# A change to a kernel

A Trainium2 kernel in Tile. Each change is traced through the code before it is run; then its result is given, and at the end why.

## The inputs

From the reference program:

~~~python
D_MODEL = 2048
BATCH = 1
SEQ = 256
DEPTH = 2
N_EVEN = (DEPTH + 1) // 2
N_ODD = DEPTH // 2
EPS = 1e-6
A_HEADS = 8
A_QK_DIM = 64
A_V_DIM = 2 * A_QK_DIM
A_QK_WIDTH = A_HEADS * 2 * A_QK_DIM
A_WIDTH = A_HEADS * A_V_DIM
ROPE_THETA = 500000.0
ROPE_DIM = A_QK_DIM // 4
Q_BLOCK = 128
B_GROUPS = 8
B_GROUP_DIM = 128
B_WIDTH = B_GROUPS * B_GROUP_DIM
B_CHUNK = 128
EVEN_IN = 2 * A_QK_WIDTH + A_WIDTH + 2 * B_WIDTH
EVEN_OUT = A_WIDTH + B_WIDTH
C_EXPAND = 128
C_HEADS = D_MODEL // C_EXPAND
C_DK = C_EXPAND
C_DV = D_MODEL // C_HEADS
C_WIDTH = C_HEADS * C_DK
C_CHUNK = 64
ODD_IN = 5 * C_WIDTH
FFN_HIDDEN = ((8 * D_MODEL // 3 + 255) // 256) * 256
kernel_name = "hybrid_diffattn_gmlp_hgrn2_encoder"
_first_inputs = setup_inputs
_narrow_inputs = setup_inputs
~~~

The reference program's inputs, by name, type and shape:

~~~text
x: float32 [1, 256, 2048]
mix_norm: float32 [2, 2048]
even_w_in: float32 [1, 2048, 5120]
even_w_out: float32 [1, 2048, 2048]
diff_lq1: float32 [1, 64]
diff_lk1: float32 [1, 64]
diff_lq2: float32 [1, 64]
diff_lk2: float32 [1, 64]
diff_subln: float32 [1, 128]
gmlp_ln_g: float32 [1, 1024]
gmlp_ln_b: float32 [1, 1024]
gmlp_w_s: float32 [1, 8, 128, 128]
gmlp_b_s: float32 [1, 8, 128]
hgrn_w_in: float32 [1, 2048, 10240]
hgrn_w_out: float32 [1, 2048, 2048]
hgrn_lower_bounds: float32 [2, 2, 2048]
hgrn_g_norm: float32 [1, 2048]
ffn_norm: float32 [2, 2048]
ffn_w_gate: float32 [2, 2048, 5632]
ffn_w_up: float32 [2, 2048, 5632]
ffn_w_down: float32 [2, 5632, 2048]
final_norm: float32 [2048]
~~~

## The kernel

This version passes the check below.

~~~python
import math
from contextlib import ExitStack
import numpy as np
import concourse.bass as bass
import concourse.tile as tile
from concourse import mybir
from concourse.masks import make_identity
from concourse._compat import with_exitstack
F32 = mybir.dt.float32
F32R = mybir.dt.float32r
U8 = mybir.dt.uint8
BF16 = mybir.dt.bfloat16
AF = mybir.ActivationFunctionType
ALU = mybir.AluOpType
AX = mybir.AxisListType
PSUM = bass.MemoryType.PSUM
P = 128
S = 256
D = 2048
NB = 512
KG = 4
HID = 5632
HEADS_A = 8
HEADS_C = 16
EPS = 1e-6
LAM_INIT = 0.8 - 0.6 * math.exp(-0.3 * 0)
GELU_C = math.sqrt(2.0 / math.pi)
LEVELS = (1, 2, 4, 8, 16, 32, 64)
SM_MIX, SM_FFN, SM_GN, SM_LB, SM_BS, SM_SUB, SM_COS, SM_SIN = 0, 32, 64, 80, 144, 152, 153, 169
SM_N = 185
def _ap(base, offset, dims):
    return bass.AP(base.tensor, base.offset + offset, [list(base.ap[0])] + [list(d) for d in dims])
AHEAD = 400
ALIGN = 128
WLO_BUFS = 2
class Lazy:
    def __init__(self, makers=()):
        self.makers = list(makers)
        self.made = []
    def get(self, i):
        while len(self.made) <= i:
            self.made.append(self.makers[len(self.made)]())
        return self.made[i]
class Groups:
    def __init__(self, halves):
        self.halves = halves
    def get(self, i):
        return self.halves.get(2 * i + 1)
@with_exitstack
def trunk(ctx: ExitStack, tc: tile.TileContext, ins, out):
    nc = tc.nc
    const = ctx.enter_context(tc.tile_pool(name="const", bufs=1))
    small = ctx.enter_context(tc.tile_pool(name="small", bufs=4))
    align = ctx.enter_context(tc.tile_pool(name="align", bufs=1))
    align.tile([P, ALIGN // 4], F32, name="pad")
    wpool = ctx.enter_context(tc.tile_pool(name="wpool", bufs=3))
    hpool = ctx.enter_context(tc.tile_pool(name="hpool", bufs=4))
    xpool = ctx.enter_context(tc.tile_pool(name="xpool", bufs=4))
    tmp = ctx.enter_context(tc.tile_pool(name="tmp", bufs=3))
    psum = {}
    psum_scope = ExitStack()
    def banks(name, **counts):
        psum_scope.close()
        psum.clear()
        for tag, n in counts.items():
            psum[tag] = psum_scope.enter_context(
                tc.tile_pool(name=f"ps_{tag}_{name}", bufs=n, space=PSUM, reuse_waits="tile"))
    def bank(tag, shape, name):
        return psum[tag].tile(shape, F32, tag=tag, name=name)
    ctx.callback(lambda: psum_scope.close())
    banks("e", tr=2, sc=2, mm=4)
    sm = const.tile([P, SM_N], F32, name="sm")
    nc.scalar.dma_start(sm, ins["smalls"])
    ident = const.tile([P, P], F32, name="ident")
    make_identity(nc, ident)
    mhalf = const.tile([P, 4], F32, name="mhalf")
    nc.gpsimd.memset(mhalf, -0.5)
    warm = const.tile([P, 4], F32, name="warm")
    nc.scalar.activation(warm, mhalf, AF.Exp)
    marks = {}
    pieces = []
    def tick():
        while pieces:
            try:
                next(pieces[0])
                return
            except StopIteration:
                pieces.pop(0)
    def finish_pieces():
        while pieces:
            tick()
    def stream(w, nbs, kgs, xs, name, after=None, fine=False, by_block=False, ahead=True):
        pss = [[bank("mm", [P, NB], f"{name}{nb}_ps{b}") for b in range(2)] for nb in nbs]
        last = len(kgs) - 1
        held = []
        xs.get(0)
        for i, kg, nb, ps in [(i, kg, nb, ps) for i, kg in enumerate(kgs) for nb, ps in zip(nbs, pss)]:
            raw = wpool.tile([P, KG, NB], F32, tag="raw", name=f"{name}_raw{i}")
            whi = wpool.tile([P, KG, NB], F32R, tag="whi", name=f"{name}_whi{i}")
            wlo = wpool.tile([P, KG, NB], F32R, tag="wlo", name=f"{name}_wlo{i}", bufs=WLO_BUFS)
            step = 1 if fine and i == 0 else KG
            for k in range(0, KG, step):
                d = slice(k, k + step)
                nc.sync.dma_start(raw[:, d], w[nb, kg, :, d])
                with ExitStack() as order:
                    if not fine:
                        order.enter_context(tc.high_priority(offset=AHEAD))
                    elif i == 0 and k > 0:
                        order.enter_context(tc.issue_after(marks["act"]))
                        order.enter_context(tc.issue_after(marks["dve"]))
                    nc.scalar.copy(whi[:, d], raw[:, d])
                    nc.vector.tensor_tensor(wlo[:, d], raw[:, d], whi[:, d].bitcast(F32), op=ALU.subtract)
            if ahead and i < last:
                xs.get(i + 1)
            held.append((i, xs.get(i), whi, wlo))
            if by_block and i == last - 1:
                continue
            order = [(g, k, b) for g in held for k in range(KG) for b in range(2)]
            if by_block and i == last:
                order = [(g, k, b) for b in range(2) for g in held for k in range(KG)]
            held = []
            for n, ((j, (xh, xl), hi, lo), k, b) in enumerate(order):
                sl = slice(b * P, (b + 1) * P)
                first = j == 0 and k == 0
                end = j == last and k == KG - 1
                nc.tensor.matmul(ps[b], xh[:, k, sl], hi[:, k, :], start=first, stop=False)
                nc.tensor.matmul(ps[b], xh[:, k, sl], lo[:, k, :], start=False, stop=False)
                nc.tensor.matmul(ps[b], xl[:, k, sl], hi[:, k, :], start=False, stop=end)
                if n == KG - 1:
                    if after is not None:
                        after(nb, i, False)
                    tick()
            if after is not None:
                after(nb, i, True)
            tick()
        return pss
    def at_end(f):
        return lambda nb, i, end: f(i) if end else None
    def sumsq(t, ss, col, name):
        for b in range(2):
            junk = tmp.tile([P, NB], BF16, tag="junk", name=f"{name}_j{b}", bufs=2)
            nc.scalar.activation(junk, t[:, b, :], AF.Square, accum_out=ss[:, b, col:col + 1])
    def rsqrt(ms, n, name):
        r = small.tile([P, n], F32, tag="rstd", name=f"{name}_rstd")
        nc.gpsimd.tensor_tensor(r, ms, mhalf[:, :n], op=ALU.pow)
        return r
    def rsqrt_mean(total, n, width, name):
        ms = small.tile([P, width], F32, tag="ms", name=f"{name}_ms")
        nc.vector.tensor_scalar(ms, total, 1.0 / n, EPS, op0=ALU.mult, op1=ALU.add)
        return rsqrt(ms, width, name)
    def halves_T(src, pool, tag, name, gains=None):
        xt = []
        def half(h):
            if not xt:
                xt.append(pool.tile([P, 2, KG, S], F32R, tag=tag, name=f"{name}_x"))
            xh, xl = xt[0][:, 0], xt[0][:, 1]
            tp = bank("tr", [P, 2, S], f"{name}_tp{h}")
            for c in range(2):
                f0 = (h * 2 + c) * P
                for b in range(2):
                    nc.tensor.transpose(tp[:, c, b * P:(b + 1) * P], src[:, b, f0:f0 + P], ident)
            if gains is None:
                d = slice(h * 2, h * 2 + 2)
                nc.scalar.copy(xh[:, d, :], tp)
                nc.vector.tensor_tensor(xl[:, d, :], tp, xh[:, d, :].bitcast(F32), op=ALU.subtract)
            else:
                for c in range(2):
                    k = h * 2 + c
                    g = gains[k]
                    marks["act"] = nc.scalar.activation(xh[:, k, :], tp[:, c, :], AF.Copy, scale=g).ins
                    marks["dve"] = nc.vector.scalar_tensor_tensor(
                        out=xl[:, k, :], in0=tp[:, c, :], scalar=g, in1=xh[:, k, :].bitcast(F32),
                        op0=ALU.mult, op1=ALU.subtract).ins
            return xh, xl
        return [lambda: half(0), lambda: half(1)]
    def to_T(*args):
        a, b = halves_T(*args)
        a()
        return b()
    def gain_cols(base, nb):
        return [sm[:, base + nb * 4 + c:base + nb * 4 + c + 1] for c in range(4)]
    def mean_square(tiles, name):
        ss = small.tile([P, 2, 4], F32, tag="ss", name=f"{name}_ss")
        r = []
        def add(nb):
            sumsq(tiles[nb], ss, nb, f"{name}_{nb}")
            if nb == 3:
                tot = small.tile([P, 2], F32, tag="tot", name=f"{name}_tot")
                nc.vector.tensor_reduce(tot, ss, axis=AX.X, op=ALU.add)
                r.append(rsqrt_mean(tot, D, 2, name))
        return add, r
    h = []
    def norm(base, name, load=False):
        state = []
        def make(nb, half):
            if half == 0:
                if load:
                    t = hpool.tile([P, 2, NB], F32, tag="h", name=f"h{nb}")
                    for c in range(4) if nb == 0 else (slice(0, NB),):
                        f = slice(c * P, (c + 1) * P) if nb == 0 else c
                        q = nc.scalar if nb == 0 and c % 2 else nc.sync
                        q.dma_start(t[:, :, f], ins["x"][:, nb * NB + f.start:nb * NB + f.stop].rearrange("(b p) f -> p b f", p=P))
                    h.append(t)
                if nb == 0:
                    state.extend(mean_square(h, name))
                parts[nb] = halves_T(h[nb], xpool, "xT", f"{name}{nb}", gain_cols(base, nb))
            x = parts[nb][half]()
            if half == 1 and not load:
                state[0](nb)
            return x
        parts = {}
        xs = Lazy([lambda nb=nb, half=half: make(nb, half) for nb in range(4) for half in range(2)])
        def squares(nb, i, end):
            if not end:
                return
            with tc.issue_after(marks["act"]):
                state[0](i)
        return xs, lambda: state[1][0], squares
    ALLK = [0, 1, 2, 3]
    def residual(nb, pd):
        for b in range(2):
            nc.vector.tensor_tensor(h[nb][:, b, :], pd[b], h[nb][:, b, :], op=ALU.add)
    P1, P2, P3, P4, P5, P6, P7 = range(7)
    PAIRS = "NSNSNSNN"
    def gate_up(l, j, xs, combos, fx, name, plain, after):
        pattern = "N" * 8 if plain else PAIRS
        bk = [bank("mm", [P, NB], f"{name}_ps{i}") for i in range(4 if plain else 7)]
        uses = {"S": [P1, P2, P3, P6, P7, P4, P5], "N": [0, 1, 2, 3] if plain else [P2, P4, P5, P3]}
        seen, final = set(), {b: p for p in range(8) for b in uses[pattern[p]]}
        def product(b, p, x, w, end):
            (xh, xl), (hi, lo) = x, w
            nc.tensor.matmul(bk[b], xh, hi, start=b not in seen, stop=False)
            nc.tensor.matmul(bk[b], xh, lo, start=False, stop=False)
            nc.tensor.matmul(bk[b], xl, hi, start=False, stop=end and final[b] == p)
            seen.add(b)
        for p in range(8):
            raw = wpool.tile([P, 4, NB], F32, tag="raw", name=f"{name}_raw{p}")
            whi = wpool.tile([P, 4, NB], F32R, tag="whi", name=f"{name}_whi{p}")
            wlo = wpool.tile([P, 4, NB], F32R, tag="wlo", name=f"{name}_wlo{p}", bufs=WLO_BUFS)
            nc.sync.dma_start(raw, ins["w_gu"][l][j, p])
            fast = pattern[p] == "S"
            with tc.high_priority(offset=AHEAD):
                d = slice(0, 3 if fast else 4)
                nc.scalar.copy(whi[:, d], raw[:, d])
                if fast:
                    t = fx.tile([P, 4, NB], F32, tag="t", name=f"{name}_t{p}")
                    thi = fx.tile([P, 4, NB], F32R, tag="thi", name=f"{name}_thi{p}")
                    tlo = fx.tile([P, 4, NB], F32R, tag="tlo", name=f"{name}_tlo{p}")
                    nc.vector.tensor_tensor(t[:, 0:2], raw[:, 0:3:2], raw[:, 3:4].broadcast_to([P, 2, NB]), op=ALU.add)
                    nc.vector.tensor_tensor(t[:, 2], t[:, 0], raw[:, 2], op=ALU.add)
                    nc.vector.tensor_tensor(t[:, 3], t[:, 2], raw[:, 1], op=ALU.add)
                    nc.scalar.copy(thi, t)
                nc.vector.tensor_tensor(wlo[:, d], raw[:, d], whi[:, d].bitcast(F32), op=ALU.subtract)
                if fast:
                    nc.vector.tensor_tensor(tlo, t, thi.bitcast(F32), op=ALU.subtract)
            xs.get(min(p + 1, 7))
            xh, xl = xs.get(p)
            k0 = p % 2 * 2
            def x(c, b):
                s = slice(b * P, (b + 1) * P)
                return xh[:, k0 + c, s], xl[:, k0 + c, s]
            def w(i):
                return whi[:, i], wlo[:, i]
            if plain:
                for b, c, i in ((0, 0, 0), (0, 1, 1), (1, 0, 0), (1, 1, 1), (2, 0, 3), (2, 1, 2), (3, 0, 3), (3, 1, 2)):
                    product(b, p, x(c, b % 2), w(i), c == 1)
                    if (b, c) == (1, 1):
                        tick()
            elif fast:
                def sums(i):
                    return combos[p][0][:, i], combos[p][1][:, i]
                def tw(i):
                    return thi[:, i], tlo[:, i]
                product(P1, p, x(0, 0), w(0), True)
                product(P2, p, x(1, 0), w(1), True)
                product(P3, p, sums(2), w(2), True)
                product(P6, p, sums(1), tw(2), True)
                product(P7, p, sums(3), tw(1), True)
                product(P4, p, x(1, 1), tw(3), True)
                product(P5, p, sums(0), tw(0), True)
            else:
                for c in range(2):
                    product(P2, p, x(c, 0), w(c), c == 1)
                for c in range(2):
                    product(P4, p, x(c, 1), w(c), c == 1)
                for c in range(2):
                    product(P5, p, x(c, 1), w(3 - c), c == 1)
                for c in range(2):
                    product(P3, p, (combos[p][0][:, c], combos[p][1][:, c]), w(3 - c), c == 1)
            after(p, bk)
            tick()
        return bk
    def make_combos(xs, cp, combos, name):
        for p in range(8):
            xh, xl = xs.get(p)
            xt = _ap(xh, 0, [[KG * S, 2], [S, KG], [1, S]]).bitcast(F32)
            k0 = p % 2 * 2
            n = 4 if PAIRS[p] == "S" else 2
            c = [cp.tile([P, n, P], F32R, tag=f"c{p}{i}", name=f"{name}_c{p}{i}", bufs=1) for i in range(2)]
            parts = tmp.tile([P, 2, n, P], F32, tag="hh", name=f"{name}_cp{p}", bufs=2)
            def x(k, b):
                return xt[:, :, k0 + k, b * P:(b + 1) * P]
            if n == 4:
                nc.vector.tensor_tensor(parts[:, :, 0], x(0, 1), x(1, 1), op=ALU.subtract)
                nc.vector.tensor_tensor(parts[:, :, 1], parts[:, :, 0], x(0, 0), op=ALU.subtract)
                nc.vector.tensor_tensor(parts[:, :, 2], parts[:, :, 1], x(1, 0), op=ALU.add)
                nc.vector.tensor_tensor(parts[:, :, 3], x(0, 0), x(0, 1), op=ALU.subtract)
            else:
                for k in range(2):
                    nc.vector.tensor_tensor(parts[:, :, k], x(k, 0), x(k, 1), op=ALU.subtract)
            nc.vector.tensor_tensor(parts[:, 0], parts[:, 0], parts[:, 1], op=ALU.add)
            nc.scalar.copy(c[0], parts[:, 0])
            nc.vector.tensor_tensor(c[1], parts[:, 0], c[0].bitcast(F32), op=ALU.subtract)
            combos.append(c)
            yield
    def ffn(l, xs, rstd, following):
        with tc.tile_pool(name=f"hT{l}", bufs=3, reuse_waits="tile") as hp:
            scope = ExitStack()
            fx = scope.enter_context(tc.tile_pool(name=f"fx{l}", bufs=1, reuse_waits="tile"))
            combos = []
            def r(b):
                return rstd()[:, b:b + 1]
            def silu(g, src, b, n):
                sg = fx.tile([P, NB], F32, tag="u", name=f"{n}_s{b}", bufs=3)
                nc.scalar.activation(sg, src, AF.Sigmoid, scale=r(b))
                nc.vector.scalar_tensor_tensor(out=g, in0=src, scalar=r(b), in1=sg, op0=ALU.mult, op1=ALU.mult)
            def gated(out, src, b, g):
                nc.vector.scalar_tensor_tensor(out=out, in0=src, scalar=r(b), in1=g, op0=ALU.mult, op1=ALU.mult)
            for blocks in (range(0, 2), range(2, 5), range(5, 8), range(8, 11)):
                halves = Lazy()
                for j in blocks:
                    n = f"f{l}_{j}"
                    plain = j == 0
                    if plain:
                        pieces.append(make_combos(xs, fx, combos, f"x{l}"))
                    elif j == 1:
                        finish_pieces()
                    early = {}
                    gs = [tmp.tile([P, NB], F32, tag="sg", name=f"{n}_g{b}", bufs=2) for b in range(2)]
                    def after(p, bk):
                        if p in (1, 3) and halves.makers:
                            halves.get(len(halves.makers) - (2 if p == 1 else 1))
                        if not plain and p == PAIRS.rindex("S"):
                            with tc.high_priority(offset=2 * AHEAD):
                                u1, u2, u3 = [fx.tile([P, NB], F32, tag="u", name=f"{n}_u{i}", bufs=3) for i in range(3)]
                                nc.scalar.copy(u1, bk[P1])
                                nc.vector.tensor_tensor(u2, bk[P6], u1, op=ALU.add)
                                nc.vector.tensor_tensor(u3, bk[P7], u2, op=ALU.add)
                                early["u"] = u1, u2, u3
                    bk = gate_up(l, j, xs, combos, fx, n, plain, after)
                    hh = tmp.tile([P, 2, NB], F32, tag="hh", name=f"{n}_hh", bufs=2)
                    with tc.high_priority(offset=2 * AHEAD):
                        if plain:
                            for b in range(2):
                                silu(gs[b], bk[b], b, n)
                                gated(hh[:, b], bk[2 + b], b, gs[b])
                        else:
                            u1, u2, u3 = early["u"]
                            nc.vector.tensor_tensor(gs[0], bk[P2], u1, op=ALU.add)
                            nc.vector.tensor_tensor(gs[1], bk[P4], u3, op=ALU.add)
                            nc.vector.tensor_tensor(hh[:, 0], bk[P5], u2, op=ALU.subtract)
                            nc.vector.tensor_tensor(hh[:, 1], bk[P5], u3, op=ALU.subtract)
                            nc.vector.tensor_tensor(hh[:, 0], bk[P3], hh[:, 0], op=ALU.add)
                            for b in range(2):
                                silu(gs[b], gs[b], b, n)
                            for b in range(2):
                                gated(hh[:, b], hh[:, b], b, gs[b])
                    halves.makers.extend(halves_T(hh, hp, "hT", f"{n}T"))
                last = blocks[0] == 8
                if last:
                    scope.close()
                    if l == 1:
                        final_tiles(scope)
                end = len(blocks) - 1
                def late(nb, i, done):
                    if (nb, i, done) == (0, 0, True):
                        halves.get(2 * end)
                    if (nb, i, done) == (1, 0, False):
                        halves.get(2 * end + 1)
                def finish(nb, pd):
                    if last and l == 1:
                        final_block(nb, pd)
                    else:
                        residual(nb, pd)
                name = f"f{l}d{blocks[0]}_"
                hts = Groups(halves)
                for nb, pd in enumerate(stream(ins["w_down"][l], [0, 1], list(blocks), hts, name, after=late, ahead=False)):
                    finish(nb, pd)
                for nb in (2, 3):
                    [pd] = stream(ins["w_down"][l], [nb], list(blocks), hts, name, after=following if last else None,
                                  by_block=last and l == 1 and nb == 3)
                    finish(nb, pd)
            scope.close()
    xs, rstd, squares = norm(SM_MIX, "e", load=True)
    even = ExitStack()
    ep = even.enter_context(tc.tile_pool(name="even", bufs=6, reuse_waits="tile"))
    cos = sm[:, SM_COS:SM_COS + 16].rearrange("p (b o d) -> p b o d", b=2, o=1).broadcast_to([P, 2, 8, 8])
    sin = sm[:, SM_SIN:SM_SIN + 16].rearrange("p (b o d) -> p b o d", b=2, o=1).broadcast_to([P, 2, 8, 8])
    def proj(nb, name, **kw):
        [ps] = stream(ins["even_w_in"], [nb], ALLK, Groups(xs), f"e_{name}", **kw)
        t = ep.tile([P, 2, NB], F32, tag="tok", name=f"e_{name}t")
        return ps, t
    def plain(nb, name, **kw):
        ps, t = proj(nb, name, **kw)
        for b in range(2):
            nc.vector.tensor_scalar(t[:, b, :], ps[b], rstd()[:, b:b + 1], None, op0=ALU.mult)
        return t
    def roped(nb, name, **kw):
        t = plain(nb, name, **kw)
        v = t.rearrange("p b (g d) -> p b g d", d=64)
        x1, x2 = v[:, :, :, 0:8], v[:, :, :, 8:16]
        r = [ep.tile([P, 2, 8, 8], F32, tag=f"rope{i}", name=f"e_{name}r{i}", bufs=1) for i in range(4)]
        nc.gpsimd.tensor_tensor(r[0], x1, cos, op=ALU.mult)
        nc.gpsimd.tensor_tensor(r[1], x2, sin, op=ALU.mult)
        nc.gpsimd.tensor_tensor(r[2], x2, cos, op=ALU.mult)
        nc.gpsimd.tensor_tensor(r[3], x1, sin, op=ALU.mult)
        nc.gpsimd.tensor_tensor(x1, r[0], r[1], op=ALU.subtract)
        nc.gpsimd.tensor_tensor(x2, r[2], r[3], op=ALU.add)
        return t
    def gelu(nb, name, **kw):
        ps, t = proj(nb, name, **kw)
        for b in range(2):
            yh = ep.tile([P, NB], F32, tag="yh", name=f"e_{name}yh{b}", bufs=2)
            nc.vector.tensor_scalar(yh, ps[b], rstd()[:, b:b + 1], 0.5, op0=ALU.mult, op1=ALU.mult)
            w = ep.tile([P, NB], F32, tag="gw", name=f"e_{name}w{b}", bufs=2)
            nc.scalar.activation(w, yh, AF.Square, scale=2.0)
            nc.vector.tensor_scalar(w, w, 0.044715, 1.0, op0=ALU.mult, op1=ALU.add)
            nc.vector.tensor_tensor(w, w, yh, op=ALU.mult)
            nc.scalar.activation(w, w, AF.Tanh, scale=2.0 * GELU_C)
            nc.vector.scalar_tensor_tensor(out=t[:, b, :], in0=w, scalar=1.0, in1=yh, op0=ALU.add, op1=ALU.mult)
        return t
    def attention(half, qt, kt, vt, o):
        qks, es, aTs = {}, {}, {}
        def cols(hh):
            return slice(hh * P, (hh + 1) * P)
        def t1(hh):
            n = f"a{half}_{hh}"
            tp = bank("tr", [P, 2, S], f"{n}_tp")
            for i, t in enumerate((qt, kt)):
                for b in range(2):
                    nc.tensor.transpose(tp[:, i, b * P:(b + 1) * P], t[:, b, cols(hh)], ident)
            hi = ep.tile([P, 2, S], F32R, tag="qkh", name=f"{n}_qkh", bufs=1)
            lo = ep.tile([P, 2, S], F32R, tag="qkl", name=f"{n}_qkl", bufs=1)
            nc.scalar.copy(hi, tp)
            nc.vector.tensor_tensor(lo, tp, hi.bitcast(F32), op=ALU.subtract)
            qks[hh] = (hi, lo)
        def s(hh):
            n = f"a{half}_{hh}"
            hi, lo = qks[hh]
            nz = small.tile([P, 2, 2], F32, tag="mx", name=f"{n}_nz")
            zs = small.tile([P, 2, 2], F32, tag="zs", name=f"{n}_zs")
            scs = [bank("sc", [P, 2, S], f"{n}_sc{c}") for c in range(2)]
            e2 = []
            for c in range(2):
                rows = slice(c * 64, (c + 1) * 64)
                for qb in range(2):
                    q = slice(qb * P, (qb + 1) * P)
                    nc.tensor.matmul(scs[c][:, qb, :], hi[rows, 0, q], hi[rows, 1, :], start=True, stop=False)
                    nc.tensor.matmul(scs[c][:, qb, :], hi[rows, 0, q], lo[rows, 1, :], start=False, stop=False)
                    nc.tensor.matmul(scs[c][:, qb, :], lo[rows, 0, q], hi[rows, 1, :], start=False, stop=True)
            for c in range(2):
                nc.vector.tensor_reduce(nz[:, c], scs[c], axis=AX.X, op=ALU.max)
                nc.vector.tensor_scalar(nz[:, c], nz[:, c], -0.125, None, op0=ALU.mult)
                e = ep.tile([P, 2, S], F32, tag="e", name=f"{n}_e{c}", bufs=3)
                for qb in range(2):
                    nc.scalar.activation(e[:, qb, :], scs[c][:, qb, :], AF.Exp, bias=nz[:, c, qb:qb + 1],
                                         scale=0.125, accum_out=zs[:, c, qb:qb + 1])
                e2.append(e)
            nc.vector.reciprocal(zs, zs)
            nc.vector.tensor_scalar(zs[:, 1], zs[:, 1], neglam, None, op0=ALU.mult)
            a = e2[0]
            for qb in range(2):
                nc.vector.tensor_scalar(a[:, qb, :], a[:, qb, :], zs[:, 0, qb:qb + 1], None, op0=ALU.mult)
                nc.vector.scalar_tensor_tensor(out=a[:, qb, :], in0=e2[1][:, qb, :], scalar=zs[:, 1, qb:qb + 1],
                                               in1=a[:, qb, :], op0=ALU.mult, op1=ALU.add)
            es[hh] = a
        def t2(hh):
            n = f"a{half}_{hh}"
            tp2 = bank("tr", [P, 2, S], f"{n}_tp2")
            for qb in range(2):
                for kc in range(2):
                    nc.tensor.transpose(tp2[:, kc, qb * P:(qb + 1) * P], es[hh][:, qb, kc * P:(kc + 1) * P], ident)
            aTs[hh] = ep.tile([P, 2, S], F32, tag="aT", name=f"{n}_aT", bufs=2)
            nc.scalar.copy(aTs[hh], tp2)
        def v(hh):
            n = f"a{half}_{hh}"
            av = bank("sc", [P, 2, P], f"{n}_av")
            for qb in range(2):
                for kc in range(2):
                    nc.tensor.matmul(av[:, qb, :], aTs[hh][:, kc, qb * P:(qb + 1) * P], vt[:, kc, cols(hh)],
                                     start=kc == 0, stop=kc == 1)
            ss = small.tile([P, 2], F32, tag="ss2", name=f"{n}_ss")
            for qb in range(2):
                junk = tmp.tile([P, P], BF16, tag="junk", name=f"{n}_j{qb}", bufs=2)
                nc.scalar.activation(junk, av[:, qb, :], AF.Square, accum_out=ss[:, qb:qb + 1])
            r = rsqrt_mean(ss, P, 2, n)
            nc.vector.tensor_tensor(o[:, :, cols(hh)], av, r.unsqueeze(2).broadcast_to([P, 2, P]), op=ALU.mult)
        for step in ([(t1, 0)], [(s, 0)], [(t1, 1)], [(t2, 0)], [(s, 1)], [(v, 0), (t1, 2)], [(t2, 1)], [(s, 2)],
                     [(v, 1), (t1, 3)], [(t2, 2)], [(s, 3)], [(v, 2)], [(t2, 3)], [(v, 3)]):
            for f, hh in step:
                f(hh)
            yield
    o = []
    neglam = subg = None
    for half in range(2):
        qt = roped(half, f"q{half}", **(dict(fine=True, after=squares) if half == 0 else {}))
        if half == 0:
            lamv = ep.tile([P, 4, 64], F32, tag="lamv", name="lamv", bufs=1)
            nc.sync.dma_start(lamv, ins["lam_vecs"].rearrange("(o a) d -> o a d", o=1).broadcast_to([P, 4, 64]))
            lamp = ep.tile([P, 2, 64], F32, tag="lamp", name="lamp", bufs=1)
            nc.vector.tensor_tensor(lamp, lamv[:, 0::2, :], lamv[:, 1::2, :], op=ALU.mult)
            lams = const.tile([P, 2], F32, name="lams")
            nc.vector.tensor_reduce(lams, lamp, axis=AX.X, op=ALU.add)
            lame = const.tile([P, 2], F32, name="lame")
            nc.scalar.activation(lame, lams, AF.Exp)
            neglam = const.tile([P, 1], F32, name="neglam")
            nc.vector.tensor_tensor(neglam, lame[:, 1:2], lame[:, 0:1], op=ALU.subtract)
            nc.vector.tensor_scalar(neglam, neglam, -LAM_INIT, None, op0=ALU.add)
            subg = const.tile([P, 1], F32, name="subg")
            nc.vector.tensor_scalar(subg, sm[:, SM_SUB:SM_SUB + 1], 1.0 - LAM_INIT, None, op0=ALU.mult)
            wsT = ep.tile([P, 8, P], F32, tag="wsT", name="wsT", bufs=1)
            nc.sync.dma_start(wsT, ins["w_sT"])
            lng = ep.tile([P, 1024], F32, tag="lng", name="lng", bufs=1)
            nc.sync.dma_start(lng, ins["ln_g"].rearrange("(o f) -> o f", o=1).broadcast_to([P, 1024]))
            lnb = ep.tile([P, 1024], F32, tag="lnb", name="lnb", bufs=1)
            nc.sync.dma_start(lnb, ins["ln_b"].rearrange("(o f) -> o f", o=1).broadcast_to([P, 1024]))
        kt = roped(2 + half, f"k{half}")
        vt = plain(4 + half, f"v{half}")
        finish_pieces()
        ot = ep.tile([P, 2, NB], F32, tag="o", name=f"oa{half}", bufs=4)
        o.append(ot)
        pieces.append(attention(half, qt, kt, vt, ot))
    vb = [gelu(8 + half, f"b{half}") for half in range(2)]
    for b in range(2):
        st = small.tile([P, 2, 6], F32, tag="bn", name=f"bn{b}")
        for half in range(2):
            nc.vector.bn_stats(st[:, half, :], vb[half][:, b, :])
        mv = small.tile([P, 2], F32, tag="mv", name=f"mv{b}")
        nc.vector.bn_aggr(mv, st)
        r = small.tile([P, 1], F32, tag="lnr", name=f"lnr{b}")
        nc.vector.tensor_scalar(r, mv[:, 1:2], EPS, None, op0=ALU.add)
        nc.gpsimd.tensor_tensor(r, r, mhalf[:, 0:1], op=ALU.pow)
        for half in range(2):
            v = vb[half][:, b, :]
            f = slice(half * NB, (half + 1) * NB)
            nc.vector.tensor_scalar(v, v, mv[:, 0:1], r, op0=ALU.subtract, op1=ALU.mult)
            nc.gpsimd.tensor_tensor(v, v, lng[:, f], op=ALU.mult)
            nc.gpsimd.tensor_tensor(v, v, lnb[:, f], op=ALU.add)
    def spatial(half, u, ob, later=0):
        for _ in range(later):
            yield
        for gp in range(2):
            sv = bank("sc", [P, 2, 2, P], f"sv{half}_{gp}")
            for gi in range(2):
                g = half * 4 + gp * 2 + gi
                c = slice((gp * 2 + gi) * P, (gp * 2 + gi + 1) * P)
                nc.tensor.matmul(sv[:, gi], wsT[:, g, :], vb[half][:, :, c], start=True, stop=True)
            for gi in range(2):
                g = half * 4 + gp * 2 + gi
                c = slice((gp * 2 + gi) * P, (gp * 2 + gi + 1) * P)
                nc.vector.scalar_tensor_tensor(out=ob[:, :, c], in0=sv[:, gi], scalar=sm[:, SM_BS + g:SM_BS + g + 1],
                                               in1=u[:, :, c], op0=ALU.add, op1=ALU.mult)
            yield
    for half in range(2):
        o.append(ep.tile([P, 2, NB], F32, tag="o", name=f"ob{half}", bufs=4))
    xo = Lazy([lambda i=i: to_T(o[i], xpool, "xT", f"eo{i}", [subg[:, 0:1]] * 4 if i < 2 else None) for i in range(4)])
    u = gelu(6, "u0")
    finish_pieces()
    pieces.append(spatial(0, u, o[2], later=2))
    def early(i):
        if i == 2:
            finish_pieces()
        if i < 3:
            xo.get(i)
    u = gelu(7, "u1", after=at_end(early))
    for _ in spatial(1, u, o[3]):
        pass
    xs, rstd, _ = norm(SM_FFN, "f0")
    for nb in range(4):
        [pd] = stream(ins["even_w_out"], [nb], ALLK, xo, "eout",
                      after=at_end(lambda i: i < 3 and xs.get(2 * i + 1)) if nb == 3 else None)
        if nb == 0:
            even.close()
        residual(nb, pd)
    xs1, rstd1, _ = norm(SM_MIX + 16, "c")
    banks("f0", tr=1, mm=7)
    def following(nb, i, end):
        at = {(2, 0, True): 0, (2, 1, False): 1, (2, 1, True): 2, (2, 2, False): 3, (3, 0, True): 4, (3, 1, True): 5}
        if (nb, i, end) in at:
            xs1.get(at[nb, i, end])
    ffn(0, xs, rstd, following)
    xs, rstd = xs1, rstd1
    banks("c", tr=2, sc=2, mm=4)
    odd = ExitStack()
    op = odd.enter_context(tc.tile_pool(name="odd", bufs=2, reuse_waits="tile"))
    def proj_c(nb, name, **kw):
        return stream(ins["hgrn_w_in"], [nb], ALLK, Groups(xs), f"c_{name}", **kw)[0]
    def gated(ps, t, times_x):
        for b in range(2):
            r = rstd()[:, b:b + 1]
            nc.scalar.activation(t[:, b, :], ps[b], AF.Sigmoid, scale=r)
            if times_x:
                nc.vector.scalar_tensor_tensor(out=t[:, b, :], in0=ps[b], scalar=r, in1=t[:, b, :],
                                               op0=ALU.mult, op1=ALU.mult)
    def scan_pair(pair, qt, ft, vt, o):
        n = f"s{pair}"
        hc = (pair % 2) * 2
        qs = op.tile([P, 2, S], F32, tag="qs", name=f"{n}_qs", bufs=1)
        F = op.tile([P, 2, 2, S], F32, tag="F", name=f"{n}_F")
        Q = op.tile([P, 2, 2, S], F32, tag="Q", name=f"{n}_Q")
        K = op.tile([P, 2, 2, S], F32, tag="K", name=f"{n}_K")
        kd = op.tile([P, 2, S], F32, tag="kd", name=f"{n}_kd", bufs=1)
        A = op.tile([P, 2, 2, S], F32, tag="A", name=f"{n}_A")
        def transposed(t, name):
            tp = bank("tr", [P, 2, S], f"{n}_{name}")
            for i in range(2):
                for b in range(2):
                    nc.tensor.transpose(tp[:, i, b * P:(b + 1) * P], t[:, b, (hc + i) * P:(hc + i + 1) * P], ident)
            return tp
        nc.scalar.copy(qs, transposed(qt, "tq"))
        for d in (1, 0):
            tp = transposed(ft[1 - d], f"tf{d}")
            for i in range(2):
                hd = pair * 2 + i
                nc.vector.tensor_scalar(F[:, d, i, :], tp[:, i, :], omlb[:, 1 - d, hd:hd + 1], lb[:, 1 - d, hd:hd + 1],
                                        op0=ALU.mult, op1=ALU.add)
            nc.vector.tensor_scalar(K[:, 1 - d], F[:, d], -1.0, 1.0, op0=ALU.mult, op1=ALU.add)
        nc.vector.tensor_tensor(Q, qs.unsqueeze(1).broadcast_to([P, 2, 2, S]), F, op=ALU.mult)
        nc.vector.tensor_tensor(kd, K[:, 0], K[:, 1], op=ALU.add)
        yield
        yield
        def scores(name, stat, mov):
            sc = bank("sc", [P, 2, 2, P], f"{n}_{name}")
            for i in range(2):
                for b in range(2):
                    nc.tensor.matmul(sc[:, i, b, :], stat(i, b), mov(i, b), start=True, stop=True)
            return sc
        def mask(j):
            return masks[:, j, :].unsqueeze(1).unsqueeze(1).broadcast_to([P, 2, 2, P])
        diag = _ap(A, 0, [[512, 2], [384, 2], [1, P]])
        sc = scores("ld", lambda i, b: kd[:, i, b * P:(b + 1) * P], lambda i, b: qs[:, i, b * P:(b + 1) * P])
        nc.vector.tensor_copy(diag, sc)
        yield
        L = S
        for m in LEVELS:
            npair = P // (2 * m)
            dims = [[2 * m, S // m], [2 * S + m, 2], [1, m]]
            def comb(X, i, b):
                return _ap(X, i * S + b * P, [[2 * m, npair], [2 * S + m, 2], [1, m]])
            kc = op.tile([P, 2, S], F32, tag="kc", name=f"{n}_kc{m}")
            nc.scalar.copy(kc, _ap(K, 0, dims))
            if m == 1:
                qc = tmp.tile([P, 2, S], F32, tag="sg", name=f"{n}_qc", bufs=2)
                nc.scalar.copy(qc, _ap(Q, 0, dims))
            sc = scores(f"l{m}", lambda i, b: kc[:, i, b * P:(b + 1) * P],
                        lambda i, b: qc[:, i, b * P:(b + 1) * P] if m == 1 else comb(Q, i, b))
            for X, t_off, t_dir in ((K, 2 * L + 1, -2 * L - 1), (Q, 1, 2 * L - 1)):
                by = _ap(F, t_off, [[2, L], [t_dir, 2], [0, m]])
                nc.vector.tensor_tensor(_ap(X, 0, dims), _ap(X, 0, dims), by, op=ALU.mult)
            if m < 64:
                nc.vector.tensor_tensor(_ap(F, 0, [[1, 2 * L]]), _ap(F, 0, [[2, 2 * L]]), _ap(F, 1, [[2, 2 * L]]), op=ALU.mult)
                L //= 2
            nc.vector.copy_predicated(diag, mask(LEVELS.index(m)), sc)
            yield
        sc = scores("lx", lambda i, b: K[:, b, i, b * P:(b + 1) * P], lambda i, b: Q[:, 1 - b, i, (1 - b) * P:(2 - b) * P])
        nc.scalar.copy(_ap(A, P, [[512, 2], [P, 2], [1, P]]), sc)
        yield
        av = bank("sc", [P, 2, 2, P], f"{n}_av")
        for i in range(2):
            for b in range(2):
                for s in range(2):
                    nc.tensor.matmul(av[:, b, i, :], A[:, i, s, b * P:(b + 1) * P], vt[:, s, (hc + i) * P:(hc + i + 1) * P],
                                     start=s == 0, stop=s == 1)
        nc.scalar.copy(o[:, :, hc * P:(hc + 2) * P].rearrange("p b (h d) -> p b h d", h=2), av)
    def scan(hg, qt, ft, vt, ot):
        a, b = [scan_pair(hg * 2 + pr, qt, ft, vt, ot) for pr in range(2)]
        for _ in range(2):
            next(a)
            yield
        active = [b, a]
        while active:
            for g in list(active):
                if next(g, "done") == "done":
                    active.remove(g)
                yield
        add_o[0](hg)
    masks = lb = omlb = None
    add_o = []
    o = []
    for hg in range(4):
        ps = proj_c(12 + hg, f"i{hg}")
        vt = op.tile([P, 2, NB], F32, tag="v", name=f"v{hg}")
        for b in range(2):
            nc.scalar.activation(vt[:, b, :], ps[b], AF.Copy, scale=rstd()[:, b:b + 1])
        if hg == 0:
            mraw = op.tile([P, 8, P], F32, tag="Q", name="mraw")
            nc.scalar.dma_start(mraw[:, 0:7], ins["masks"])
            masks = op.tile([P, 8, P], U8, tag="masks", name="masks", bufs=1)
            nc.gpsimd.tensor_copy(masks[:, 0:7], mraw[:, 0:7])
            lraw = sm[:, SM_LB:SM_LB + 64].rearrange("p (d l h) -> p d l h", d=2, l=2)
            lmx = const.tile([P, 2, 16], F32, name="lmx")
            nc.vector.tensor_tensor(lmx, lraw[:, :, 0], lraw[:, :, 1], op=ALU.max)
            lex = const.tile([P, 2, 2, 16], F32, name="lex")
            for l in range(2):
                nc.vector.tensor_tensor(lex[:, :, l], lraw[:, :, l], lmx, op=ALU.subtract)
            nc.scalar.activation(lex, lex, AF.Exp)
            lsum = const.tile([P, 2, 16], F32, name="lsum")
            nc.vector.tensor_tensor(lsum, lex[:, :, 0], lex[:, :, 1], op=ALU.add)
            nc.vector.reciprocal(lsum, lsum)
            for l in range(2):
                nc.vector.tensor_tensor(lex[:, :, l], lex[:, :, l], lsum, op=ALU.mult)
            lb = const.tile([P, 2, 16], F32, name="lb")
            nc.vector.tensor_tensor(lb, lex[:, :, 0], lex[:, :, 1], op=ALU.add)
            nc.vector.tensor_tensor(lb, lb, lex[:, :, 0], op=ALU.subtract)
            omlb = const.tile([P, 2, 16], F32, name="omlb")
            nc.vector.tensor_scalar(omlb, lb, -1.0, 1.0, op0=ALU.mult, op1=ALU.add)
        qt = op.tile([P, 2, NB], F32, tag="q", name=f"q{hg}", bufs=1)
        gated(proj_c(hg, f"q{hg}"), qt, True)
        ft = []
        for d in range(2):
            ps = proj_c(4 + 4 * d + hg, f"f{d}{hg}")
            t = op.tile([P, 2, NB], F32, tag=f"f{d}", name=f"f{d}_{hg}", bufs=1)
            if d == 0:
                finish_pieces()
            gated(ps, t, False)
            ft.append(t)
        ot = op.tile([P, 2, NB], F32, tag="o", name=f"o{hg}", bufs=4)
        o.append(ot)
        if hg == 0:
            add_o.extend(mean_square(o, "o"))
        pieces.append(scan(hg, qt, ft, vt, ot))
    xo = Lazy()
    gts = []
    def early(i):
        if i < 3:
            xo.get(i)
    for nb in range(4):
        ps = proj_c(16 + nb, f"g{nb}", after=at_end(early) if nb == 3 else None)
        gt = tmp.tile([P, 2, NB], F32, tag="hh", name=f"g{nb}t", bufs=2)
        gated(ps, gt, True)
        if nb == 3:
            finish_pieces()
        nc.vector.tensor_tensor(o[nb], gt, o[nb], op=ALU.mult)
        xo.makers.append(lambda nb=nb: to_T(o[nb], xpool, "xT", f"co{nb}", gain_cols(SM_GN, nb)))
    ro = add_o[1][0]
    xs, rstd, _ = norm(SM_FFN + 16, "f1")
    for nb in range(4):
        [pd] = stream(ins["hgrn_w_out"], [nb], ALLK, xo, "cout",
                      after=at_end(lambda i: i < 3 and xs.get(2 * i + 1)) if nb == 3 else None)
        if nb == 0:
            odd.close()
        for b in range(2):
            nc.vector.scalar_tensor_tensor(out=h[nb][:, b, :], in0=pd[b], scalar=ro[:, b:b + 1], in1=h[nb][:, b, :],
                                           op0=ALU.mult, op1=ALU.add)
    banks("f1", tr=1, mm=7)
    def final_tiles(scope):
        nonlocal fn, fo, fss, pre
        fp = scope.enter_context(tc.tile_pool(name="fin", bufs=1, reuse_waits="tile"))
        fn = fp.tile([P, D], F32, name="fn")
        nc.scalar.dma_start(fn, ins["final_norm"].rearrange("(o f) -> o f", o=1).broadcast_to([P, D]))
        fo = fp.tile([P, 2, D], F32, name="fo")
        fss = fp.tile([P, 2, 4], F32, name="fss")
        pre = fp.tile([P, 2], F32, name="pre")
    fn = fo = fss = pre = None
    def final_block(nb, pd):
        f = slice(nb * NB, (nb + 1) * NB)
        if nb < 3:
            residual(nb, pd)
            sumsq(h[nb], fss, nb, f"fin_{nb}")
            for b in range(2):
                nc.gpsimd.tensor_tensor(fo[:, b, f], h[nb][:, b, :], fn[:, f], op=ALU.mult)
            if nb == 2:
                nc.vector.tensor_reduce(pre, fss[:, :, 0:3], axis=AX.X, op=ALU.add)
                nc.vector.tensor_scalar(pre, pre, 1.0 / D, EPS, op0=ALU.mult, op1=ALU.add)
            return
        for b in range(2):
            t = h[nb][:, b, :]
            nc.vector.tensor_tensor(t, pd[b], t, op=ALU.add)
            junk = tmp.tile([P, NB], BF16, tag="junk", name=f"fin_3_j{b}", bufs=2)
            nc.scalar.activation(junk, t, AF.Square, accum_out=fss[:, b, 3:4])
            ms = small.tile([P, 1], F32, tag="ms", name=f"fin_ms{b}")
            nc.vector.scalar_tensor_tensor(out=ms, in0=fss[:, b, 3:4], scalar=1.0 / D, in1=pre[:, b:b + 1],
                                           op0=ALU.mult, op1=ALU.add)
            r = rsqrt(ms, 1, f"fin{b}")
            nc.vector.tensor_scalar(fo[:, b, 0:NB], fo[:, b, 0:NB], r, None, op0=ALU.mult)
            nc.scalar.activation(fo[:, b, NB:2 * NB], fo[:, b, NB:2 * NB], AF.Copy, scale=r)
            nc.sync.dma_start(out[b * P:(b + 1) * P, 0:2 * NB], fo[:, b, 0:2 * NB])
            nc.vector.scalar_tensor_tensor(out=fo[:, b, f], in0=t, scalar=r, in1=fn[:, f], op0=ALU.mult, op1=ALU.mult)
            nc.scalar.activation(fo[:, b, 2 * NB:3 * NB], fo[:, b, 2 * NB:3 * NB], AF.Copy, scale=r)
            nc.sync.dma_start(out[b * P:(b + 1) * P, 2 * NB:], fo[:, b, 2 * NB:])
    ffn(1, xs, rstd, None)
def _blocks(w):
    k, n = w.shape
    return np.ascontiguousarray(w.reshape(k // (P * KG), KG, P, n // NB, NB).transpose(3, 0, 2, 1, 4))
def _pairs(gate, up):
    k, n = gate.shape
    g, u = [w.reshape(k // (2 * P), 2, P, n // NB, NB).transpose(3, 0, 2, 1, 4) for w in (gate, up)]
    return np.ascontiguousarray(np.concatenate([g, u[:, :, :, ::-1]], axis=3))
def _cols(a):
    a = np.asarray(a)
    a = a.reshape(-1, a.shape[-1] // P, P)
    return a.transpose(2, 0, 1).reshape(P, -1)
def _rope_tables():
    half = 8
    inv = np.float32(500000.0) ** (-np.arange(half, dtype=np.float32) / np.float32(half))
    ang = np.arange(S, dtype=np.float32)[:, None] * inv.astype(np.float32)[None, :]
    def lay(t):
        return t.astype(np.float32).reshape(2, P, half).transpose(1, 0, 2).reshape(P, 2 * half)
    return lay(np.cos(ang)), lay(np.sin(ang))
def _masks():
    i = np.arange(P)
    out = np.zeros((P, 7, P), np.float32)
    for j, m in enumerate(LEVELS):
        out[:, j] = (i[:, None] // (2 * m) == i[None, :] // (2 * m)) & (i[:, None] // m != i[None, :] // m)
    return out
def _arrays(i):
    i = {k: np.asarray(v) for k, v in i.items()}
    cos, sin = _rope_tables()
    smalls = np.concatenate([
        _cols(i["mix_norm"]), _cols(i["ffn_norm"]), _cols(i["hgrn_g_norm"]), _cols(i["hgrn_lower_bounds"]),
        _cols(i["gmlp_b_s"][0]), _cols(i["diff_subln"]), cos, sin], axis=1)
    assert smalls.shape == (P, SM_N)
    a = {
        "x": np.ascontiguousarray(i["x"][0]),
        "smalls": np.ascontiguousarray(smalls),
        "lam_vecs": np.concatenate([i["diff_lq1"], i["diff_lk1"], i["diff_lq2"], i["diff_lk2"]], axis=0),
        "w_sT": np.ascontiguousarray(i["gmlp_w_s"][0].transpose(2, 0, 1)),
        "ln_g": np.ascontiguousarray(i["gmlp_ln_g"][0]),
        "ln_b": np.ascontiguousarray(i["gmlp_ln_b"][0]),
        "masks": _masks(),
        "final_norm": np.ascontiguousarray(i["final_norm"]),
        "even_w_in": _blocks(i["even_w_in"][0]),
        "even_w_out": _blocks(i["even_w_out"][0]),
        "hgrn_w_in": _blocks(i["hgrn_w_in"][0]),
        "hgrn_w_out": _blocks(i["hgrn_w_out"][0]),
    }
    for l in range(2):
        a[f"w_down{l}"] = _blocks(i["ffn_w_down"][l])
        a[f"w_gu{l}"] = _pairs(i["ffn_w_gate"][l], i["ffn_w_up"][l])
    return a
def kernel(**inputs):
    import concourse.bacc as bacc
    from concourse.bass_utils import run_bass_kernel_spmd
    nc = bacc.Bacc("TRN2", target_bir_lowering=False, num_devices=1)
    arrays = _arrays(inputs)
    ins = {k: nc.dram_tensor(f"in_{k}", a.shape, mybir.dt.from_np(a.dtype), kind="ExternalInput").ap()
           for k, a in arrays.items()}
    for k in ("gu", "down"):
        ins[f"w_{k}"] = [ins[f"w_{k}{l}"] for l in range(2)]
    out = nc.dram_tensor("out_0", (S, D), F32, kind="ExternalOutput").ap()
    with tile.TileContext(nc) as tc:
        trunk(tc, ins, out)
    r = run_bass_kernel_spmd(nc, [{f"in_{k}": a for k, a in arrays.items()}], core_ids=[0])
    return r.results[0]["out_0"].reshape(1, S, D)
~~~

## The check

Each version is built for the chip and then run in the instruction-level simulator with its race detector on. The run must end, and the outputs must be finite and agree with the reference within bounds. A version can fail by a data race, a semaphore race, a deadlock, NaN or inf, wrong values, a read of memory that it has not written, or a refusal by the build. The simulator fills memory that was never written with NaN and refuses most reads of bytes that still belong to an earlier tile. Tile gives a tile its slot at its first write; tiles of one tag take their slots in the order in which the code first writes them, while other ready work may be reordered; a deadlock over slots is found when the kernel is built. The race detector takes semaphore waits and drains, with what follows from them, as order. Queue order serves between TensorE's matmuls and transposes, except in the row-tile case below; on another engine it does not order a compute instruction's write after an earlier compute instruction's read, whatever the distance. It also counts as data races, when nothing orders them, two engines on one PSUM bank and 32-partition quadrant, reads included; two matmuls from different row tiles of one tiling mode into one bank and quadrant; and two Pool instructions in which different Q7 cores both read or both write the same 16 partitions, the cores being counted from each operand's start partition. A wait on an engine's compute instruction covers its earlier compute instructions. Most reads of SBUF or PSUM bytes last written under another tensor's name are refused, padding included.

## Change 1, to the kernel above

~~~diff
--- before.py
+++ after.py
@@ -15,6 +15,7 @@
 AX = mybir.AxisListType
 PSUM = bass.MemoryType.PSUM
 P = 128
+H = P // 2
 S = 256
 D = 2048
 NB = 512
@@ -643,17 +644,25 @@
         yield
         L = S
         for m in LEVELS:
-            npair = P // (2 * m)
             dims = [[2 * m, S // m], [2 * S + m, 2], [1, m]]
-            def comb(X, i, b):
-                return _ap(X, i * S + b * P, [[2 * m, npair], [2 * S + m, 2], [1, m]])
+            def comb(X, i, t0):
+                if m == H:
+                    return _ap(X, i * S + t0 + (2 * S if t0 % P else 0), [[1, m]])
+                return _ap(X, i * S + t0, [[2 * m, H // (2 * m)], [2 * S + m, 2], [1, m]])
             kc = op.tile([P, 2, S], F32, tag="kc", name=f"{n}_kc{m}")
             nc.scalar.copy(kc, _ap(K, 0, dims))
             if m == 1:
                 qc = tmp.tile([P, 2, S], F32, tag="sg", name=f"{n}_qc", bufs=2)
                 nc.scalar.copy(qc, _ap(Q, 0, dims))
-            sc = scores(f"l{m}", lambda i, b: kc[:, i, b * P:(b + 1) * P],
-                        lambda i, b: qc[:, i, b * P:(b + 1) * P] if m == 1 else comb(Q, i, b))
+            sc = bank("sc", [P, 2, 2, P], f"{n}_l{m}")
+            for i in range(2):
+                for b in range(2):
+                    for half in range(2):
+                        s0 = half * H
+                        t0 = H - s0 if m == H else s0
+                        q = qc[:, i, b * P + t0:b * P + t0 + H] if m == 1 else comb(Q, i, b * P + t0)
+                        nc.tensor.matmul(sc[s0:s0 + H, i, b, t0:t0 + H], kc[:, i, b * P + s0:b * P + s0 + H], q,
+                                         start=True, stop=True)
             for X, t_off, t_dir in ((K, 2 * L + 1, -2 * L - 1), (Q, 1, 2 * L - 1)):
                 by = _ap(F, t_off, [[2, L], [t_dir, 2], [0, m]])
                 nc.vector.tensor_tensor(_ap(X, 0, dims), _ap(X, 0, dims), by, op=ALU.mult)
~~~

### Trace

1. The hunks, in order.
- Hunk 1 adds `H = P // 2` = 64.
- Hunk 2a drops `npair` and rewrites `comb(X, i, t0)`: a 64-column view of `Q`, with a special case at `m == H`.
- Hunk 2b replaces the `scores` call of each level by `bank("sc", [P, 2, 2, P], ...)` and 8 matmuls. Each writes `sc[s0:s0+64, i, b, t0:t0+64]`, with stationary `kc[:, i, b*P+s0 : +64]` and a 64-column moving operand, `start=True, stop=True`. Pool `ps_sc_c` (bufs 2, tag `sc`), tile shape and name are unchanged.

2. Name `H`: no other `H` exists in the kernel (`HID`, `HEADS_A` and `h` are distinct), and `npair` had no user outside the old `comb`.

3. Does the new `comb` read the same columns as the old one for m < 64? `Q` is [P, 2, 2, S]: d steps 512 = 2*S, i steps 256. The old view at `i*S + b*P` had dims [[2m, 128/2m], [512+m, 2], [1, m]]. Column c = j*2m + e*m + r reads offset j*2m + e*(512+m) + r, that is token c of direction e.
- m=2, t0=0: dims [[4,16],[514,2],[1,2]], 64 elements, old columns 0..63. With t0=64 the base moves 64, which is pair 16: old columns 64..127.
- m=32: dims [[64,1],[544,2],[1,32]], offsets 0..31 and 544..575 from the base. Old columns 64..127 were j=1, base+64, the same as the new base.
- Highest offset: i=1, b=1, t0=64: 256+192+544+31 = 1023, the last element of the 1024.
- m=1 uses `qc[:, i, b*P+t0 : +64]`, a plain slice of the copy written by `nc.scalar.copy(qc, ...)`.
The columns match.

4. The case m=64. The old view was [[128,1],[576,2],[1,64]]: columns 0..63 from d=0, columns 64..127 at offset 512+64. The argument passed is `b*P + t0`. For b=1, t0=0 it is 128, `128 % P` = 0, offset `i*S+128`, d=0. For b=1, t0=64 it is 192, remainder 64, offset `i*S+192+512`, d=1. Both equal the old addresses; for i=1 the last element is 256+704+63 = 1023, in bounds.

5. Which blocks of `sc` are written? Partition is the key index s, column the query index t. For m < 64, `t0 = s0`: blocks (0..63, 0..63) and (64..127, 64..127) of each (i, b). For m=64, `t0 = H - s0`: blocks (0..63, 64..127) and (64..127, 0..63). The mask is `s//(2m) == t//(2m) & s//m != t//m`. For m ≤ 32 it is true only within one 2m block, so within one 64-block. For m=64 the first term always holds and the second selects the off-diagonal blocks. Every masked element is therefore computed, as sum over d of kc[d,s]*q[d,t], the same value as before.

6. Operand legality. Stationary [128, 64] fp32 from partition 0, moving [128, 64], output on PSUM partitions 0..63 or 64..127. The Trainium skill, "TensorE: Matmul & The Clock Gate", states that the output's start partition is the column tile, at 0/32/64/96, and the row tile comes from the operands' start partition. Starts 0 and 64 are legal. All matmuls use rows 0..127, a single row tile, so the conflict between row tiles does not arise and queue order serves. The other tiled matmuls, in `attention`, belong to the `ps_sc_e` pool, closed long before.

7. Written-bits. Each matmul has `start=True`, which clears the bits of the bank on its two quadrants and overwrites its own columns. Nothing accumulates in these tiles, so clearing another block's bits costs nothing; the data stays.

8. The reader is unchanged: `nc.vector.copy_predicated(diag, mask(LEVELS.index(m)), sc)`. Its data operand is the whole tile, 128 partitions × 512 fp32 = 2 KiB per partition. Who writes all of those bytes under the name `s0_l1` before this read? Formerly four matmuls, each 128 partitions × 128 columns, covered the 512 columns. Now, for m=1, partitions 0..63 get columns 0..63 of each (i, b) and partitions 64..127 get columns 64..127. Partitions 0..63 × columns 64..127 and partitions 64..127 × columns 0..63 have no writer. That is 1 KiB of the 2 KiB on every partition. No memset or other write to `sc` stands between `bank(...)` and the `copy_predicated`.

9. What do those bytes hold? Order of `sc` tiles for hg=0, from `scan`: `a` is advanced twice, then `active = [b, a]` alternates. `b` yields, `a` runs `scores("ld")` (`s0_ld`, first slot), `b` yields a second time, `a` runs level 1 (`s0_l1`, second slot), `b` runs `s1_ld` (the slot of `s0_ld`), `a` runs `s0_l2` (the slot of `s0_l1`), `b` runs `s1_l1` (the slot of `s1_ld`).
- `s0_l1` is the first tile in its slot since `banks("c", ...)`. Phase `f0` used all 8 banks (tr=1, mm=7) with full 2 KiB tiles, so the unwritten half was last written under an `f0` tile name.
- `s1_l1` follows `s1_ld`, which wrote the whole bank under that name.
- `s0_l64` reads diagonal blocks it never writes, left by an earlier tile of the tag.
In each case the access pattern of the read covers bytes of an earlier tile.

10. Does the mask spare the read? The mask is 0 over every unwritten element (step 5), so no stale value reaches `diag`, and `A` stays right in value. The operand, however, is the full [P, 2, 2, P] view, and the predicate selects which elements are written, not which addresses the pattern names. The Trainium skill does not say how a predicated copy fetches masked-off inputs. The check refuses most reads of bytes last written under another tensor's name, padding included, which fits this operand.

11. Remaining places. Ordering: the matmuls read `Q` and `kc` before the in-place `tensor_tensor` on `K` and `Q`; the code order is as before and Tile draws the waits from the new views, all inside `Q`. The copy depends on all 8 writers of `sc`. Slot use is one `sc` tile per level as before, so no new slot cycle forms, and no SBUF or PSUM space is added.

12. Weighing. The arithmetic, bounds, tile positions and written-bits close in steps 3 to 7, and the build should accept the kernel. The partial fill of `sc` in steps 8 to 10 holds on every schedule and is met at the first level of the first scan, in the `copy_predicated` from `s0_l1`. Wrong values are not expected, since the mask discards those elements. A pass would need the simulator to check only masked-in elements. The forecast is a refused read of PSUM bytes that still belong to an earlier tile.

Verdict before the run: it reads memory that it has not written, or goes out of bounds (chance of passing: 10 in 100).

### Result

The version read memory that it had not written, or went out of bounds.

~~~text
RuntimeError: Attempt to read data for psum tensor s0_l1_8334 (id: 250) accessed memory that's potentially conflicting with
  - f0d8_0_ps1_7144 (line 70, id: 216)
~~~

## Trying a fix

Steps 8 and 9 found it: the refused tensor `s0_l1_8334` is the half-filled level-1 tile, and `f0d8_0_ps1_7144` is the earlier `f0` tile in its bank. A repair must make `copy_predicated` name only the 64 by 64 blocks that each level's matmuls write.

~~~diff
--- before.py
+++ after.py
@@ -670,5 +670,8 @@
                 nc.vector.tensor_tensor(_ap(F, 0, [[1, 2 * L]]), _ap(F, 0, [[2, 2 * L]]), _ap(F, 1, [[2, 2 * L]]), op=ALU.mult)
                 L //= 2
-            nc.vector.copy_predicated(diag, mask(LEVELS.index(m)), sc)
+            for s0 in (0, H):
+                t0 = H - s0 if m == H else s0
+                at = (slice(s0, s0 + H), slice(None), slice(None), slice(t0, t0 + H))
+                nc.vector.copy_predicated(diag[at], mask(LEVELS.index(m))[at], sc[at])
             yield
         sc = scores("lx", lambda i, b: K[:, b, i, b * P:(b + 1) * P], lambda i, b: Q[:, 1 - b, i, (1 - b) * P:(2 - b) * P])
~~~

Each copy covers one partition half and the columns which that level's matmuls wrote, so all bytes it reads carry the tile's own name; the skipped blocks have mask zero. Output, mask and data start on the same partition, 0 or 64. No space or slot is added. The remaining risks are slicing the broadcast mask and a check that treats the strided PSUM read as one span. A pass is likely. Chance of passing: 87 in 100.

The patched version passed the check.

The pass confirms that reading only the written blocks ends the refusal at every level; the patched version was not run on a chip. The patch cures the read itself and keeps all 64-wide matmuls. It gives up one whole-tile copy for two half-height copies per level. Cutting the operand was not the only possible repair, as the try's "must" has it: writing the remaining blocks of `sc` under its own name before the copy would also meet the rule. The other `sc` readers in `scan_pair`, after `ld`, `lx` and `av`, read tiles written in full and need no mending.

## Why change 1 failed

The deciding rule comes from the check: most reads of bytes last written under another tensor's name are refused, here whatever the mask holds over them. Before the change the four matmuls of `scores` filled all 512 columns on 128 partitions, so the whole-tile copy was safe. By `_masks` no stale element is selected into `diag`, so likely only the checker objects; the failing version was not run on a chip.

The trace in hindsight. Step 8 decided it by counting written bytes against the reader's whole operand, and step 9 placed the first such read. Step 10 rested on an open point, whether masked-off elements count as read; the refusal shows that the simulator counts them. The patched version keeps the same matmuls and `comb`, which supports steps 3 to 7 in the simulator, including the build's acceptance of outputs starting at partitions 0 and 64.

To carry over. When a change narrows the writes of a tile to sub-blocks, compare the written partitions and columns with the full access pattern of every reader of that tile. The check counts a predicated copy as reading its whole data operand, so every byte of that operand must have been written under the tile's own name even where the mask is 0: cut the operand to the written blocks, or write the rest first.
